# A change to a kernel

A Trainium2 kernel in raw Bass. Each change is traced through the code before it is run; then its result is given, and at the end why.

## The inputs

From the reference program:

~~~python
D_MODEL = 1024
BATCH = 1
SEQ = 512
DEPTH = 1
CHUNK = 64
Q_BLOCK = 128
CONV_DIM = D_MODEL // 2
CONV_WIDTH = 3
N_HEADS = 8
NOPE_DIM = 64
ROPE_DIM = 32
V_DIM = 64
Q_LORA = 384
KV_LORA = 256
ROPE_THETA = 10000.0
D_FF = 2816
PLE_DIM = 256
EPS = 1e-6
QK_DIM = NOPE_DIM + ROPE_DIM
SPLIT_SIZES = (CONV_DIM, CONV_DIM, CONV_DIM, Q_LORA, KV_LORA, ROPE_DIM, D_MODEL, D_MODEL)
N_IN = CONV_DIM * 3 + Q_LORA + KV_LORA + ROPE_DIM + 2 * D_MODEL
DEPTH_2 = 2
N_MIXERS = 3
EXPAND = 2
D_INNER = EXPAND * D_MODEL
GLA_HEADS = 4
GLA_DK = D_MODEL // GLA_HEADS
GLA_DV = D_INNER // GLA_HEADS
GLA_RANK = 16
GLA_GATE_NORM = 16.0
GLA_CHUNK = 64
DSA_HEADS = 16
DSA_HEAD_DIM = D_INNER // DSA_HEADS
IDX_HEADS = 8
IDX_DIM = 64
TOPK_MAX = 256
ATTN_SCALE = DSA_HEAD_DIM ** -0.5
INDEX_SCALE = (IDX_HEADS ** -0.5) * (IDX_DIM ** -0.5)
CONV_WIDTH_2 = 31
ROPE_THETA_2 = 500000.0
DSA_ROT_DIM = DSA_HEAD_DIM // 4
IDX_ROT_DIM = IDX_DIM // 4
ALPHA = (2 * DEPTH_2) ** 0.25
NORM_EPS = 1e-5
def setup_inputs(seed=0):
    out = dict(first_inputs(seed))
    for name, value in second_inputs(seed + 1).items():
        if name != "x":
            out[name + "_2"] = value
    return out
def setup_inputs(seed=0):
    import zlib
    import numpy as np
    out = dict(_drawn_inputs(seed))
    spreads = {}
    factors = {'g_q_lat': 8.0,
     'g_kv_lat': 7.359,
     'b_ffn_conv': 7.149,
     'gla_b_a_2': 7.194,
     'gla_gn_g_2': 8.0}
    for name, (base, spread) in spreads.items():
        noise = np.random.default_rng([zlib.crc32(name.encode()), seed]).standard_normal(out[name].shape)
        drawn = base * np.exp(spread * noise) if base else spread * noise
        out[name] = __import__('jax').numpy.asarray(drawn.astype(out[name].dtype))
    for name, factor in factors.items():
        out[name] = (out[name] * factor).astype(out[name].dtype)
    return out
~~~

## The kernel

This version passes the check below. Parts that the changes do not touch are left out, as marked.

~~~python
import numpy as np
from contextlib import ExitStack
import concourse.bass as bass
from concourse import mybir
F32 = mybir.dt.float32
F32R = mybir.dt.float32r
I32 = mybir.dt.int32
U32 = mybir.dt.uint32
ACT = mybir.ActivationFunctionType
ALU = mybir.AluOpType
P = 128
T = 512
QT = T // P
D = 1024
KD = D // P
# ... lines 16 to 20 left out
JF = DFF // P
# ... lines 22 to 27 left out
GH, GDK, GDV, GRANK = 4, 256, 512, 16
# ... lines 29 to 39 left out
STAGES = [("lat", 6), ("attn", NH + 3 * JC + 2), ("mix", 3 * KD), ("wo", KD), ("res1", 1),
          ("up0", 2 * HJ), ("down0", 12), ("up1", 2 * HJ), ("down1", 12),
          ("res2", 1), ("ple1", KD),
          ("gla_a", 6), ("gla", 16 * GH - 4), ("ln1", 2), ("ple2", KD),
          ("idx", 7), ("dsa", 3 * DH),
          ("ln2", 2), ("ple3", KD)]
U0 = {}
_n = 0
for _name, _count in STAGES:
    U0[_name] = _n
# ... lines 50 to 61 left out
ATTN_ACT = [("qf", 1), ("kh", 1), ("e1", 0), ("e0", 0), ("e2", 0), ("qh", 1), ("n0", 0), ("n1", 0), ("cy0", 0), ("h1", 0), ("h0", 0),
            ("n2", 0), ("e0", 1), ("e1", 1), ("e3", 0), ("h2", 0), ("n3", 0), ("h3", 0), ("n1", 1), ("qf", 2), ("e3", 1), ("chi", 0),
            ("e2", 1), ("n3", 1), ("n0", 1), ("h1", 1), ("oh", 0), ("h0", 1), ("n2", 1), ("kh", 2), ("h3", 1), ("h2", 1), ("qh", 2),
# ... lines 65 to 73 left out
def gla_set(kind, p):
    if kind == "g":
        return [f"g{b}_{p}" for b in GLA_BLOCKS]
    return [f"{x}_{p}" for x in {"v": ("v0", "v1", "v2", "v3"), "k": ("q0", "k0", "q1", "k1"), "y": ("y0", "y1", "y2", "y3")}[kind]]
# ... lines 78 to 95 left out
DSA_ACT = [("qf", 1), ("h3", -1), ("h2", -1), ("e0", 0), ("e1", 0), ("n0", 0), ("e3", 0), ("n1", 0), ("h0", 0), ("oh", -1),
           ("n3", 0), ("qh", 1), ("e2", 0), ("h1", 0), ("n2", 0), ("z", 0)]
# ... lines 98 to 115 left out
CONST_COLS = [("ident", P), ("ones", T), ("mla_bias", T), ("causal", T), ("tri", P), ("reset", T),
# ... lines 117 to 126 left out
    def __init__(self, sem, names, n=1):
        self.sem, self.names, self.n = sem, names, n
# ... lines 129 to 132 left out
    def at(self, name, i=0):
        return i * self.per + (self.credit + self.names.index(name) + 1)
    def done(self, ins, name):
        assert self.names[self.next] == name, (self.names[self.next], name)
        self.next = (self.next + 1) % self.per
        ins.then_inc(self.sem, 1)
# ... lines 139 to 144 left out
def build(nc, ins, out):
    ctx = ExitStack()
    with ctx:
# ... lines 148 to 159 left out
        ebuf = eb[:, 0:8, :]
        fbuf = eb[:, 8:16, :]
        r2 = sb("r2", [P, 32 * T], F32R)
        fx = sb("fx", [P, 12, T], F32)
# ... lines 164 to 168 left out
        ps = [ctx.enter_context(nc.psum_tensor(f"bank{b}", [P, T], F32)) for b in range(8)]
# ... lines 170 to 174 left out
        ident, ones = const("ident"), const("ones")[:, 0:P]
        rs, acc, sq = fx[:, 0, :], fx[:, 1, :], fx[:, 2, :]
        def pair(at, n, x=r2):
# ... lines 178 to 194 left out
        p_hi, p_lo = pair(24, 2)
# ... lines 196 to 206 left out
        def gate_tile(n):
            return h[:, n] if n < KD else ebuf[:, n - KD]
# ... lines 209 to 244 left out
        split_ready = sem("split_ready")
        unit_done = sem("unit_done")
# ... lines 247 to 254 left out
        S = {}
        def stage(name, n, act, dve, pe):
            S[name] = {"act": Steps(sem(f"act_{name}"), act, n), "dve": Steps(sem(f"dve_{name}"), dve, n),
                       "pe": Steps(sem(f"pe_{name}"), pe, n)}
        M8 = range(KD)
        stage("start", 1,
              [f"{a}{m}" for m in M8 for a in ("hi", "sq")] + ["sqrt", "sin", "abs"],
              [f"{a}{m}" for m in M8 for a in ("lo", "acc") if (a, m) != ("acc", 0)]
# ... lines 263 to 265 left out
        stage("lat", 1,
              [f"sq{b}" for b in LB[:4]] + ["sqrt_q", "sq4", "hi0", "hi1", "hi2", "sqrt_kv", "hi3", "hi4", "cos"],
# ... lines 268 to 271 left out
        stage("attn", 1,
# ... lines 273 to 276 left out
        stage("mix", KD // 2,
              sum([[f"sa{x}", f"sb{x}", f"hi{x}"] for x in "ab"], []),
              sum([[f"{a}{x}" for a in ("ga", "gb", "ma", "mb", "mx", "lo")] for x in "ab"], []), [])
        stage("wo", 1, ["ph0", "ph1"] + [f"{a}{m}" for m in range(KD - 1) for a in ("f", "sq")] + [f"sq{KD - 1}", f"f{KD - 1}"],
              ["pl0", "pl1"] + [f"v{m}" for m in range(1, KD - 1)], [])
        stage("res1", 1, ["e0", "sqrt", "e1", "hi0", "e2", "e3", "hi1"]
              + [x for m in range(0, KD, 2) for x in ([f"hi{m}", f"hi{m + 1}"] if m else []) + [f"{a}{m + n}" for n in range(2) for a in ("k", "sq")]]
              + ["sqrt2", "row2"],
              ["rs"] + [x for m in range(0, KD, 2) for x in [f"{a}{m + n}" for n in range(2) for a in ("sc", "h")] + [f"lo{m}", f"lo{m + 1}"]] + ["rs2"],
              ["e0", "sum", "e1", "root", "e2"] + [f"r{m}" for m in M8] + ["row2"])
        for half in (0, 1):
            stage(f"up{half}", HJ, ["g0", "ge", "v0", "hi"],
                  ["g", "g1", "g2", "v", "v1", "v2", "pr", "lo"], [])
            if half == 0:
                stage("rope", 1, ["sin", "abs", "cos", "ph0", "ph1"],
                      ["pos", "ang0", "ang1", "turn", "whole", "red1", "red2", "red3", "clip", "quarter", "sin0", "sin1", "pl0", "pl1"], [])
                stage("down0", 2, [f"f{m}" for m in range(4)], [], [])
            else:
                stage("down1", 1, [f"sq{m}" for m in M8],
                      ["f0", "f1", "v1"] + [f"{a}{m}" for m in range(2, KD - 2) for a in "fv"] + [f"f{KD - 2}", f"v{KD - 2}", f"f{KD - 1}"], [])
        def res_pairs(first, later):
# ... lines 298 to 310 stand in the diff
        def gla_keys_act(b, p):
            return gla_names(p, f"x{b}kt", f"h{b}kt", *[f"x{b}s{j}" for j in range(QT)])
        def gla_queries_act(b, p):
            return gla_names(p, f"h{b}ks", *[f"x{b}j{j}" for j in range(QT)])
        def gla_scan_dve(b, p):
            return gla_names(p, f"s64{b}", f"sgl{b}", f"ne{b}", f"po{b}")
# ... lines 317 to 324 left out
        gla_dve = (gla_names(0, "g0", "g1") + gla_scan_dve(0, 0) + gla_names(0, *[f"g{m}" for m in range(2, KD)], "m0qt", "l0qt", "m0kt", "l0kt", "m0ks", "l0ks")
# ... lines 326 to 328 left out
        for p in range(GH):
# ... lines 330 to 353 left out
            OUT, Y = [f"o{b}" for b in GLA_BLOCKS], [f"y{m}" for m in M8 if m % 2 == 0]
# ... lines 355 to 361 left out
        stage("gla", 1, gla_act, gla_dve, gla_pe)
        def ln_stage(name):
            stage(name, 1, ["ph0", "ph1", "s2n"] + [f"sq{m}" for m in M8] + [f"e{m}" for m in range(4)] + ["sqrt", "e4", "e5", "hi0", "e6", "hi1", "e7", "h0", "h1"]
                  + [f"{a}{m}" for m in range(2, KD) for a in ("hi", "h")],
                  ["pl0", "pl1", "y0", "y1", "s1", "y2", "s2", "c0", "y3", "s3", "c1", "v1", "y4", "s4", "c2", "v2", "c3", "y5", "s5", "v3", "c4",
                   "y6", "s6", "v4", "c5", "v5", "c6", "y7", "c7", "v6", "mu", "dl", "dd", "var", "rs", "a0", "a1", "b0", "b1"]
                  + [x for m in M8 for x in [f"lo{m}"] + ([f"a{m + 2}", f"b{m + 2}"] if m < KD - 2 else [])],
                  ["y0", "y2", "row", "part", "y4", "y6", "e0", "e1", "total", "e2", "squares", "e4", "e5", "mean", "root", "e6"])
        def ple_stage(name, t):
            first = ["g0", "g1", "hi0", "g2", "hi1", "t0", "g3", "hi2", "t1", "hi3", "t2", "t3"]
            late = [x for m in range(4, KD) for x in (f"g{m}", f"hi{m}", f"t{m}")]
            if t:
                stage(name, 1, first + late,
                      [x for m in range(4) for x in [f"e{m}"] + ([f"lo{m - 1}"] if m else []) + [f"h{m}"]] + ["lo3"]
                      + [x for m in range(4, KD) for x in (f"e{m}", f"h{m}", f"lo{m}")], [])
            else:
                stage(name, 1, [f"g{m}" for m in M8], [f"{a}{m}" for m in M8 for a in ("e", "h")], [])
        ln_stage("ln1")
# ... lines 380 to 386 left out
        for g, (n, first, end, tiles) in enumerate(index_groups()):
# ... lines 388 to 393 left out
        stage("idx", 1, idx_act, idx_dve + ["ca2", "ca3"]
# ... lines 395 to 401 left out
        stage("dsa", 1, dsa_act,
# ... lines 403 to 406 left out
        ORDER = ["start", "lat", "attn", "mix", "wo", "res1", "up0", "rope", "down0", "up1", "down1", "res2",
                 "ple1", "res3", "gla_a", "gla", "ln1", "ple2", "idx", "dsa", "ln2", "ple3"]
        value_rows, weight_rows = fx[:, 2, :], fx[0:IH, 1, :]
        LN_BANKS = {"ln1": (4, 5, 6, 3), "ln2": (5, 6, 7, 2)}
# ... lines 411 to 424 left out
        def enter(eng, who, name, others=("act", "dve", "pe"), after=None, drained=True):
            k = ORDER.index(name)
            if k:
                before = S[after or ORDER[k - 1]][who]
# ... lines 429 to 433 left out
            mine = S[name][who]
            eng.sem_inc(mine.sem, mine.credit)
            for other in others:
                if other != who:
                    eng.wait_ge(S[name][other].sem, S[name][other].credit)
            return S[name]["act"], S[name]["dve"], S[name]["pe"]
        block = ctx.enter_context(nc.Block())
        @block.sync
        def _(sp):
# ... lines 443 to 485 left out
            for i, name in enumerate(("positions", "positions_2")):
# ... lines 487 to 497 left out
            gla_first, gla_rounds = U0["gla"] // RAW, U0["ln1"] // RAW
# ... lines 499 to 537 left out
            end = S[ORDER[-1]]
            for m in M8:
# ... lines 540 to 588 left out
        def _(pe):
            def split_mm(o, ah, al, bh, bl, start, stop, skip=False):
                pe.matmul(o, ah, bh, start=start, stop=False, skip_group_check=skip)
                pe.matmul(o, ah, bl, start=False, stop=False, skip_group_check=skip)
                return pe.matmul(o, al, bh, start=False, stop=stop, skip_group_check=skip)
            def blocks(o, s, kbs, xh, xl, stop=True, start=True):
                for n, (kb, k) in enumerate(kbs):
# ... lines 596 to 601 left out
            def full_sum(bank, x=acc):
                return pe.matmul(ps[bank][:, :], ones, x, start=True, stop=True)
            def row_sum(bank, column, *tiles):
                for t in range(QT):
                    for n, x in enumerate(tiles):
                        mm = pe.matmul(ps[bank][:, column + t:column + t + 1], x[:, t * P:(t + 1) * P], ones[:, 0:1],
# ... lines 608 to 613 left out
            def blockwise(u0, before, units=range(4)):
                d = S[before]["dve"]
# ... lines 616 to 635 left out
            z.done(row_sum(4, 0, acc), "sum_q")
# ... lines 637 to 800 left out
            mix_d = S["mix"]["dve"]
# ... lines 802 to 804 left out
            for m in range(KD):
                u = U0["wo"] + m
                pe.wait_ge(split_ready, u + 1)
                if m >= 2:
                    pe.wait_ge(a.sem, a.at(f"sq{m - 2}"))
# ... lines 810 to 815 left out
            def ple_part(name, m, bank, xh, xl):
                z, u = S[name]["pe"], U0[name]
# ... lines 818 to 828 left out
            pe.wait_ge(wo_a.sem, wo_a.at(f"sq{KD - 1}"))
            z.done(row_sum(5, 0, acc, fx[:, 11, :]), "sum")
# ... lines 831 to 836 left out
            def square_row(m):
                pe.wait_ge(a.sem, a.at(f"sq{m}"))
                x = fx[:, (2, 11)[m % 2], :]
                for t in range(QT):
                    mm = pe.matmul(ps[5][:, t:t + 1], x[:, t * P:(t + 1) * P], ones[:, 0:1], start=m == 0 and t == 0, stop=m == KD - 1,
                                   skip_group_check=True)
# ... lines 843 to 865 left out
            pe.wait_ge(a.sem, a.at(f"sq{KD - 2}"))
# ... lines 867 to 871 left out
            for half in (0, 1):
# ... lines 873 to 875 left out
                if half:
                    for n in range(2):
                        unit(u + n, (u + n) % 2, 4 + n)
                    with pe.Fori(0, (HJ - 1) // 2) as i:
                        for e in range(2):
                            blk = i * 2 + (1 + e)
                            for n, x in enumerate("gv"):
                                pe.wait_ge(d.sem, d.at("pr" if x == "g" else "lo", blk - 2))
                                unit(blk * 2 + (u + n), (u + n) % 2, (4 if e else 6) + n)
                else:
# ... lines 886 to 890 left out
                    for blk in range(4, HJ):
                        for n, x in enumerate("gv"):
# ... lines 893 to 897 left out
                up_d = S[f"up{half}"]["dve"]
# ... lines 899 to 956 left out
            rope_d = S["rope"]["dve"]
            pe.wait_ge(rope_d.sem, rope_d.at("pl1"))
            pe.wait_ge(down_d.sem, down_d.at(f"f{KD - 2}"))
            ple_part("res2", 4, 2, p_hi, p_lo)
            pe.wait_ge(down_d.sem, down_d.at(f"v{KD - 2}"))
            pe.wait_ge(down_a.sem, down_a.at(f"sq{KD - 1}"))
            z.done(row_sum(5, 0, acc, fx[:, 11, :]), "sum")
            ple_part("res2", 5, 3, p_hi, p_lo)
            pe.wait_ge(d.sem, d.at("rs"))
            z.done(row(ps[6], ln_column(4)), "root")
            for m in (2, 3):
                pe.wait_ge(a.sem, a.at(f"e{m + 2}"))
                ple_part("res2", m + 4, m, p_hi, p_lo)
            enter(pe, "pe", "ple1", ())
            res_blockwise(U0["ple1"], a, d, True)
            for m in range(4, KD):
# ... lines 973 to 990 stand in the diff
            res_blockwise(u, res3_a, res3_d, False, range(3))
            pe.wait_ge(split_ready, u + 4)
            blocks(ps[4][:, :], (u + 3) % 2, [(k, k) for k in range(KD - 2)], op_hi, op_lo, stop=False)
            pe.wait_ge(res3_d.sem, res3_d.at(f"lo{KD - 1}"))
            blocks(ps[4][:, :], (u + 3) % 2, [(k, k) for k in range(KD - 2, KD)], op_hi, op_lo, start=False).then_inc(unit_done, 1)
            res_blockwise(u + 1, res3_a, res3_d, False, range(3, 4))
# ... lines 997 to 1000 left out
                mm = pe.matmul(ps[4 + (m + 1) % 4][:, :], w_hi[0:rank_rows, (u + 5) % 2, m], ga_hi[0:rank_rows, 0], start=True, stop=True)
                if m < KD - 1:
                    z.done(mm, f"a{m}")
                else:
                    mm.then_inc(unit_done, 1)
            qt_h, kt_h, ks_h = ga_hi[:, 0], ga_hi[:, 1], ga_hi[:, 2]
            qt_l, kt_l, ks_l = ga_lo[:, 0], ga_lo[:, 1], ga_lo[:, 2]
            qj_h, qj_l = ga_hi[:, 3:5].rearrange("p k t -> p (k t)"), ga_lo[:, 3:5].rearrange("p k t -> p (k t)")
            ath, atl = at_hi.rearrange("p k t -> p (k t)"), at_lo.rearrange("p k t -> p (k t)")
            gla_d = d
            a, d, z = enter(pe, "pe", "gla", ())
            def gla_gate(b, p):
                if p == 0:
                    pe.wait_ge(gla_d.sem, gla_d.at(f"mn{4 + (3, 0, 1, 2).index(b)}"))
                    bank = 4 + (b + 2) % 4
                else:
                    bank = b
                    if p < GH - 1:
                        pe.wait_ge(a.sem, a.at(f"{('k0', 'q1', 'k1', 'q0')[b]}c_{p + 1}"))
# ... lines 1020 to 1022 left out
                        pe.wait_ge(d.sem, d.at(f"vl3_{p}"))
                u = gla_unit(f"g{b}_{p}")
                unit(u, u % 2, bank)
            def gla_values(c, p):
                u = gla_unit(f"v{c}_{p}")
                pe.wait_ge(split_ready, u + 1)
                for t in range(QT):
                    if c == 0:
                        if p:
                            pe.wait_ge(a.sem, a.at(f"{('k0', 'q1', 'k1', 'q0')[t]}c_{p}"))
                        if p >= 2:
                            pe.wait_ge(a.sem, a.at(f"z{t}_{p - 1}"))
                    for kk in range(2):
                        k = 2 * c + kk
                        wh = w_hi[:, u % 2, 4 * kk:4 * kk + 4].rearrange("p k n -> p (k n)")
                        wl = w_lo[:, u % 2, 4 * kk:4 * kk + 4].rearrange("p k n -> p (k n)")
                        mm = split_mm(ps[t][:, :], op_hi[:, k, t * P:(t + 1) * P], op_lo[:, k, t * P:(t + 1) * P],
                                      wh, wl, k == 0, k == KD - 1)
                mm.then_inc(unit_done, 1)
# ... lines 1042 to 1080 left out
            def gla_project(p, first=0, end=KD):
                oh, ol = gla_gated_out(p)
                name = "" if p == GH - 1 else f"_{p}"
                stage = S["ln1" if p == GH - 1 else "gla"]
                yd, yz = stage["dve"], stage["pe"]
                for m in range(first, end):
                    if p == GH - 1 and m == 3:
                        first_mean("ln1")
# ... lines 1089 to 1113 left out
            def first_mean(name):
                d, z = S[name]["dve"], S[name]["pe"]
# ... lines 1116 to 1118 left out
            def ln_rows(name):
                a, d, z = S[name]["act"], S[name]["dve"], S[name]["pe"]
                def project(m):
# ... lines 1122 to 1129 left out
                    mm = blocks(ps[m % 3][:, :], (U0[name] + c) % 2, [(2 * (m % 4) + n, n) for n in range(2)], p_hi, p_lo)
# ... lines 1131 to 1153 left out
            def ln_blockwise(u0, name):
                a, d = S[name]["act"], S[name]["dve"]
# ... lines 1156 to 1215 left out
            enter(pe, "pe", "ln1", (), drained=False)
# ... lines 1217 to 1223 left out
            ln_rows("ln1")
            ple_tail("ple2", "ln1")
            before_a, before = S["ple2"]["act"], S["ple2"]["dve"]
# ... lines 1227 to 1257 left out
            for g, (gate, first, end, tiles) in enumerate(index_groups()):
# ... lines 1259 to 1280 left out
            ln_d, ln_z = S["ln2"]["dve"], S["ln2"]["pe"]
# ... lines 1282 to 1398 left out
        def sweep(sqs):
            return lambda n: fx[:, sqs[n % 2], :]
        @block.scalar
        def _(act):
            def hi(steps, name, o, i_):
                steps.done(act.activation(o, i_, ACT.Copy), name)
            def root(steps, name, o, bank, n, eps):
                steps.done(act.activation(o, ps[bank][:, :], ACT.Sqrt, bias=const(eps), scale=1.0 / n), name)
# ... lines 1407 to 1413 left out
            def split_p(a, k, o=p_hi):
# ... lines 1415 to 1417 left out
            def proj_out(name, m, bank):
                a, z = S[name]["act"], S[name]["pe"]
# ... lines 1420 to 1423 left out
                hi(a, f"e{m}", ebuf[:, m, :], ps[bank][:, :])
# ... lines 1425 to 1428 left out
            sqs = sweep((2, 11))
            for m in M8:
                act.wait_ge(x_in[m // 2] if m else x_first, 16)
                a.done(act.activation(op_hi[:, m], h[:, m], ACT.Copy, scale=gcol("g_mix_pre", m)), f"hi{m}")
                if m >= 3:
                    act.wait_ge(d.sem, d.at(f"acc{m - 2}"))
                a.done(act.activation(sqs(m) if m else ps[7][:, :], h[:, m], ACT.Square), f"sq{m}")
# ... lines 1436 to 1442 left out
            def latent_square(b):
# ... lines 1444 to 1447 left out
                a.done(act.activation(o, fx[:, 3 + b, :], ACT.Square), f"sq{b}")
            def latent_root(name, column, n):
                act.wait_ge(z.sem, z.at(f"sum_{name}"))
                a.done(act.activation(column, ps[4][:, 0:QT], ACT.Sqrt, bias=const("eps"), scale=1.0 / n), f"sqrt_{name}")
# ... lines 1452 to 1490 left out
            def mla_exp(q, n):
                act.wait_ge(d.sem, d.at(f"m{q}_{n}"))
                p = mla_probs(q)
                a.done(act.activation(p, p, ACT.Exp, bias=st[:, 40 + q:41 + q], scale=-1.0, accum_out=st[:, 44 + q:45 + q]), f"e{q}_{n}")
            def mla_normalise(q, n):
                act.wait_ge(d.sem, d.at(f"r{0 if q < 2 else q}_{n}"))
                p = mla_probs(q)
                a.done(act.activation(p, p, ACT.Copy, scale=st[:, 48 + q:49 + q]), f"n{q}_{n}")
# ... lines 1499 to 1516 left out
            for p in range(NH // 2):
# ... lines 1518 to 1529 left out
                a.done(act.activation(conv_y, conv_c, ACT.Copy, scale=gcol("conv_a_w", p + 2 * JC)), f"cy0_{p}")
# ... lines 1531 to 1558 left out
            with act.Fori(0, KD // 2) as i:
                for m, x in enumerate("ab"):
                    for n, g in enumerate(("a", "b")):
# ... lines 1562 to 1570 left out
            def wo_out(m):
                a.done(act.activation(fbuf[:, m], ps[m % 2][:, :], ACT.Copy), f"f{m}")
            def wo_square(m):
                if m >= 2:
                    act.wait_ge(d.sem, d.at(f"v{max(m - 2, 1)}"))
                a.done(act.activation(sqs(m), ps[m % 2][:, :], ACT.Square), f"sq{m}")
# ... lines 1577 to 1584 left out
            def res1_high(m):
                act.wait_ge(d.sem, d.at(f"h{m}"))
                a.done(act.activation(op_hi[:, m], res_tile(m), ACT.Copy, scale=gcol("g_ffn_pre", m)), f"hi{m}")
            def res1_keep(m):
                act.wait_ge(d.sem, d.at(f"lo{m}"))
                a.done(act.activation(h[:, m], res_tile(m), ACT.Copy), f"k{m}")
                if m >= 2:
                    act.wait_ge(z.sem, z.at(f"r{m - 2}"))
                a.done(act.activation(sqs(m), res_tile(m), ACT.Square), f"sq{m}")
            proj_out("res1", 0, 2)
            act.wait_ge(z.sem, z.at("sum"))
            a.done(act.activation(ln_column(4), ps[5][:, 0:QT], ACT.Sqrt, bias=const("eps"), scale=1.0 / D), "sqrt")
# ... lines 1597 to 1609 left out
            a.done(act.activation(ln_column(3), ps[5][:, 0:QT], ACT.Sqrt, bias=const("eps"), scale=1.0 / D), "sqrt2")
            act.wait_ge(z.sem, z.at("row2"))
            hi(a, "row2", rs, ps[6][:, :])
            for half in (0, 1):
                name = f"up{half}"
                a, d, z = enter(act, "act", name)
                def ffn_block(i, banks):
                    for n, x in enumerate("gv"):
# ... lines 1618 to 1621 left out
                        a.done(act.activation(fx[:, 5 + n, :], ps[banks + n][:, :], ACT.Identity, bias=gcol("b_ffn_conv", blk),
                                              scale=gcol("conv_ffn_w", blk + 4 * JF)), f"{x}0")
                        if n == 0:
                            act.wait_ge(d.sem, d.at("g2", i))
# ... lines 1626 to 1640 left out
                if half == 0:
                    for i in range(2):
                        for m in range(4):
                            act.wait_ge(unit_done, i * 6 + (U0[name] + 3 * (m // 2) + 2 + m % 2))
                            a.done(act.activation(fbuf[:, 4 * i + m], ps[m][:, :], ACT.Copy), f"f{m}")
                            if i == 0 and m == 2:
                                ra, rd = S["rope"]["act"], S["rope"]["dve"]
# ... lines 1648 to 1656 left out
                else:
                    load_roots()
                    for m in M8:
# ... lines 1660 to 1662 left out
                        a.done(act.activation(sqs(m), fbuf[:, m], ACT.Square), f"sq{m}")
            def res_root(bank):
                act.wait_ge(z.sem, z.at("sum"))
                a.done(act.activation(ln_column(4), ps[bank][:, 0:QT], ACT.Sqrt, bias=const("eps"), scale=1.0 / D), "sqrt")
# ... lines 1667 to 1669 left out
            def res2_keep(m):
                act.wait_ge(d.sem, d.at(f"lo{m}"))
                a.done(act.activation(h[:, m], res_tile(m), ACT.Copy), f"k{m}")
# ... lines 1673 to 1687 left out
            a, d, z = enter(act, "act", "ple1", ())
            def ple1_sigmoid(m):
                act.wait_ge(unit_done, U0["ple1"] + max(m, 3) + 1)
                a.done(act.activation(ps[m][:, :], ps[m][:, :], ACT.Sigmoid), f"g{m}")
            def ple1_square(m):
                act.wait_ge(d.sem, d.at(f"e{m}"))
                if m >= 2:
                    act.wait_ge(d.sem, d.at(f"v{max(m - 2, 1)}"))
                a.done(act.activation(sqs(m), ebuf[:, m], ACT.Square), f"sq{m}")
            ple1_sigmoid(0)
            ple1_sigmoid(1)
            ple1_square(0)
            ple1_sigmoid(2)
            ple1_square(1)
            ple1_sigmoid(3)
            ple1_square(2)
# ... lines 1704 to 1710 stand in the diff
                a.done(act.activation(fbuf[:, m], last_tile(m), ACT.Copy, scale=ALPHA), f"t{m}")
            a, d, z = enter(act, "act", "res3", ())
            res_root(4)
            for m in range(0, KD, 2):
                res_high(m, last_tile)
                res_high(m + 1, last_tile)
                res3_scaled(m)
                res3_scaled(m + 1)
            a, d, z = enter(act, "act", "gla_a")
            load_p(ins["p_2"][0:2])
# ... lines 1721 to 1735 stand in the diff
                    a.done(act.activation(ebuf[:, m], ebuf[:, m], ACT.Exp, scale=-1.0), f"ex{m}")
                for m in some:
                    act.wait_ge(a.sem, a.at(f"ex{m}"))
                    a.done(act.activation(ebuf[:, m], ebuf[:, m], ACT.Ln, bias=const("one")), f"ln{m}")
            g64, gl = fx[:, 3, :], fx[:, 4, :]
            ex, tm = fx[:, 5:7, :].rearrange("p k t -> p (k t)"), fx[:, 7:9, :].rearrange("p k t -> p (k t)")
# ... lines 1742 to 1745 left out
            def gla_copy_out(n, p):
                if p >= GH:
                    return
                c = QK.index(n)
                act.wait_ge(unit_done, gla_unit(f"{n}_{p}") + 1)
                act.wait_ge(d.sem, d.at(f"m{n[1]}{'j3' if n[0] == 'q' else 'ks'}_{p - 1}"))
                a.done(act.activation(h[:, c], ps[(3, 1, 0, 2)[c]][:, :], ACT.Copy, scale=GDK ** -0.5 if c < 2 else 1.0), f"{n}c_{p}")
# ... lines 1753 to 1760 left out
            def gla_query_decay(b, p):
# ... lines 1762 to 1764 left out
                a.done(act.activation(ex[:, 0:T], g64, ACT.Exp, scale=inv), f"x{b}qt_{p}")
# ... lines 1766 to 1774 left out
            def gla_key_decay(b, p):
# ... lines 1776 to 1778 left out
                a.done(act.activation(ex[:, 0:T], g64, ACT.Exp, scale=-inv), f"x{b}kt_{p}")
            def gla_key_high(b, p):
# ... lines 1781 to 1784 left out
                for j in range(QT):
                    t = slice(j * P, (j + 1) * P)
                    a.done(act.activation(ex[:, t], gl[:, t], ACT.Exp, scale=-inv, bias=st[:, 8 * b + 4 + j:8 * b + 5 + j]), f"x{b}s{j}_{p}")
            def gla_state_high(b, p):
# ... lines 1789 to 1792 left out
                for j in range(QT):
                    q0, n = q_span(j)
                    a.done(act.activation(ex[:, q0:q0 + n], gl[:, T - n:T], ACT.Exp, scale=inv, bias=st[:, 8 * b + j:8 * b + j + 1]), f"x{b}j{j}_{p}")
# ... lines 1796 to 1813 left out
            def gla_squares(p):
                for n, b in enumerate(GLA_BLOCKS):
# ... lines 1816 to 1896 left out
            def layer_norm(name, k, n):
                a, d, z = enter(act, "act", name, ())
                def project_out(m):
# ... lines 1900 to 1903 left out
                    hi(a, f"e{m}", ebuf[:, m, :], ps[m % 3][:, :])
# ... lines 1905 to 1913 left out
                a.done(act.activation(ln_column(0), ps[LN_BANKS[name][3]][:, 0:QT], ACT.Copy, scale=1.0 / (2 * P)), "s2n")
                for m in M8:
# ... lines 1916 to 1918 left out
                    a.done(act.activation(ln_square(m), ln_centred(m), ACT.Square), f"sq{m}")
# ... lines 1920 to 1934 left out
            layer_norm("ln1", 2, 0)
# ... lines 1936 to 1942 left out
            def ple_scaled(m):
                act.wait_ge(d.sem, d.at(f"lo{m}"))
                a.done(act.activation(fbuf[:, m], ps[m][:, :], ACT.Copy, scale=ALPHA), f"t{m}")
# ... lines 1946 to 1964 left out
            for b in range(5):
                if b == 3:
                    act.wait_ge(unit_done, u + 5)
                    a.done(act.activation(weight_rows, ps[INDEX_BANKS[4]][ID:ID + IH, :], ACT.Copy, scale=INDEX_SCALE), "wf")
                act.wait_ge(d.sem, d.at(f"qa{b}"))
                bank = ps[INDEX_BANKS[b]]
                for n, rows in enumerate(half_rows):
# ... lines 1972 to 1982 left out
            for g, (gate, first, end, tiles) in enumerate(index_groups()):
# ... lines 1984 to 2009 left out
            def dsa_exp(q, n):
                act.wait_ge(d.sem, d.at(f"m{q}_{n}"))
                p = dsa_probs(q)
                a.done(act.activation(p, p, ACT.Exp, bias=st[:, 40 + q:41 + q], scale=-1.0, accum_out=st[:, 44 + q:45 + q]), f"e{q}_{n}")
            def dsa_normalise(q, n):
                act.wait_ge(d.sem, d.at(f"r{0 if q < 2 else q}_{n}"))
                p = dsa_probs(q)
                a.done(act.activation(p, p, ACT.Copy, scale=st[:, 48 + q:49 + q]), f"n{q}_{n}")
# ... lines 2018 to 2061 left out
            for m in M8:
                ple_sigmoid("ple3", m)
        @block.vector
        def _(dve):
            def lo(steps, name, o, src, high):
                steps.done(dve.tensor_tensor(o, src, high.bitcast(F32), ALU.subtract), name)
            def mul(steps, name, o, x, y):
                steps.done(dve.tensor_tensor(o, x, y, ALU.mult), name)
# ... lines 2070 to 2073 left out
            def sync(steps, name, i=0):
                dve.wait_ge(steps.sem, steps.at(name, i))
            def at(tile, i):
                return tile[:, bass.ds(i, 1), :].rearrange("p a t -> p (a t)")
            def accumulate(steps, name, first, s, total=acc):
# ... lines 2079 to 2087 left out
            def rotate(steps, step, n, i, f, tmp, table, rows, half):
# ... lines 2089 to 2093 left out
                elif step == "qc":
                    sync(steps, f"sw{n}", i)
                    mul(steps, f"qc{n}", f[rows, :], f[rows, :], rope_cos[rows, table, :])
                elif step == "ss":
                    mul(steps, f"ss{n}", tmp[rows, :], tmp[rows, :], rope_sin[rows, table, :])
# ... lines 2099 to 2101 left out
            def angles(d, ang, turns, pos, tables):
                sync(d, "pos")
                for n, t in enumerate(tables):
# ... lines 2105 to 2111 left out
                for n, part in enumerate(TURN):
# ... lines 2113 to 2118 left out
            def signed(d, tables):
                for n, t in enumerate(tables):
# ... lines 2121 to 2124 left out
            sqs = sweep((2, 11))
            for m in M8:
                sync(a, f"hi{m}")
                stt(d, f"lo{m}", op_lo[:, m], h[:, m], gcol("g_mix_pre", m), op_hi[:, m].bitcast(F32), ALU.mult, ALU.subtract)
                if m:
                    sync(a, f"sq{m}")
                    if m > 1:
                        sync(d, f"acc{m - 1}")
                    add(d, f"acc{m}", acc if m == KD - 1 else ps[7][:, :], ps[7][:, :], sqs(m))
# ... lines 2134 to 2141 left out
            def scaled(b):
                dve.wait_ge(unit_done, U0["lat"] + max(b, 3) + 1)
                mul(d, f"z{b}" if b < 5 else "kr", lat[:, b] if b < 5 else fx[:, 8, :], ps[b if b < 4 else b + 1][:, :], rs)
# ... lines 2145 to 2154 left out
            sync(S["start"]["dve"], "rs")
            for b in LB[:3]:
                scaled(b)
            for b in (1, 2):
                sync(a, f"sq{b}")
                if b == 2:
                    sync(d, "acc1")
                add(d, f"acc{b}", acc if b == 2 else ps[7][:, :], ps[7][:, :], fx[:, (2, 11)[b - 1], :])
            scaled(3)
            quarter(S["start"]["act"], d, fx[:, 10:11, :])
# ... lines 2165 to 2187 left out
            mul(d, "swap_sin", tmp, tmp, rope_sin[:, 0, :])
            sync(a, "cos")
            mul(d, "kr_cos", kr, kr, rope_cos[:, 0, :])
            sync(d, "kr_cos")
            add(d, "kr_rot", kr, kr, tmp)
            mul(d, "rs2", rs_square, rs, rs)
# ... lines 2194 to 2216 left out
            def mla_mask(q, n):
# ... lines 2218 to 2221 left out
                d.done(dve.tensor_tensor_reduce(out=mla_probs(q), in0=ps[3 + q % 2][:, 0:P * (q + 1)],
                                                in1=const("mla_bias")[:, T - P * (q + 1):T], scale=-MLA_SCALE,
# ... lines 2224 to 2240 left out
            def conv_scaled(step, j):
# ... lines 2242 to 2247 left out
                mul(d, f"{step}_{j}", {"ct": conv_a, "cc": conv_c, "cb": conv_b}[step], ps[1 + n % 2][:, :],
# ... lines 2249 to 2266 left out
            for p in range(NH // 2):
# ... lines 2268 to 2294 left out
                mul(d, f"cya_{p}", conv_y, conv_y, conv_b)
# ... lines 2296 to 2314 left out
            def mix_column(i, m, x, gate_a, gate_b, both):
                u = i * 6 + U0["mix"]
                ga, gb = fx[:, 3 + 2 * m, :], fx[:, 4 + 2 * m, :]
                dve.wait_ge(unit_done, u + gate_a)
                mul(d, f"ga{x}", ga, ps[4 * m][:, :], rs)
                dve.wait_ge(unit_done, u + gate_b)
                mul(d, f"gb{x}", gb, ps[4 * m + 1][:, :], rs)
                dve.wait_ge(unit_done, u + both)
                sync(a, f"sa{x}", i)
                mul(d, f"ma{x}", ga, ps[4 * m + 2][:, :], ga)
                sync(a, f"sb{x}", i)
                mul(d, f"mb{x}", gb, ps[4 * m + 3][:, :], gb)
# ... lines 2327 to 2332 left out
            with dve.Fori(1, KD // 2) as i:
                for m, x in enumerate("ab"):
                    mix_column(i, m, x, 3 * m + 1, 3 * m + 2, 3 * m + 3)
            def split_p(a, d, o_hi=p_hi, o_lo=p_lo):
# ... lines 2337 to 2341 left out
            for m in range(1, KD - 1):
                sync(a, f"sq{m}")
                if m > 1:
                    sync(d, f"v{m - 1}")
                add(d, f"v{m}", ps[3][:, :] if m < KD - 2 else acc, sqs(m), sqs(0) if m == 1 else ps[3][:, :])
            a, d, z = enter(dve, "dve", "res1", ())
            def res1_sum(m):
                if m >= 2:
                    sync(a, f"sq{m - 2}")
# ... lines 2351 to 2366 left out
            for half in (0, 1):
                name = f"up{half}"
                a, d, z = enter(dve, "dve", name)
                def ffn_block(i, ready, banks):
                    for n, x in enumerate("gv"):
# ... lines 2372 to 2374 left out
                        mul(d, x, c[:, :], c[:, :], rs)
# ... lines 2376 to 2379 left out
                    sync(d, "v2", i)
                    sync(a, "ge", i)
                    prod = ps[banks + 1][:, :]
                    mul(d, "pr", prod, ps[banks][:, :], fx[:, 6, :])
# ... lines 2384 to 2404 left out
                if half:
# ... lines 2406 to 2408 left out
                    def down_squares(m):
                        sync(a, f"sq{m}")
                        if m > 1:
                            sync(d, f"v{m - 1}")
                        add(d, f"v{m}", ps[6][:, :] if m < KD - 2 else acc, sqs(m), sqs(0) if m == 1 else ps[6][:, :])
# ... lines 2414 to 2436 left out
            a, d, z = enter(dve, "dve", "ple1", ())
            def ple1_gated(m):
                sync(a, f"g{m}")
                mul(d, f"e{m}", ebuf[:, m], ps[m][:, :], ebuf[:, m])
            def ple1_squares(m):
                sync(a, f"sq{m}")
                if m > 1:
                    sync(d, f"v{m - 1}")
                add(d, f"v{m}", ps[0][:, :] if m < KD - 2 else acc, sqs(m), sqs(0) if m == 1 else ps[0][:, :])
            ple1_gated(0)
            ple1_gated(1)
            ple1_gated(2)
            ple1_squares(1)
            ple1_gated(3)
            ple1_squares(2)
            ple1_squares(3)
            for m in range(4, KD - 1):
# ... lines 2454 to 2459 stand in the diff
            sync(z, "root")
            for m in range(0, KD, 2):
                res_sum(m, ebuf, "g_ple_post", ps[5][:, :], last_tile, "t")
                res_sum(m + 1, ebuf, "g_ple_post", ps[5][:, :], last_tile, "t")
                res_low(m, last_tile)
                res_low(m + 1, last_tile)
            a, d, z = enter(dve, "dve", "gla_a")
# ... lines 2467 to 2469 left out
            sync(a, "ah1")
# ... lines 2471 to 2475 left out
            for m in M8:
                sync(a, f"ab{m}")
                d.done(dve.tensor_scalar(gate_low(m), ps[4 + (m + 1) % 4][:, :], gcol("gla_b_a_2", m), 0.0, ALU.add, ALU.min), f"mn{m}")
            gate_a, gate_d = a, d
            g64, gl = fx[:, 3, :], fx[:, 4, :]
            ex, tm = fx[:, 5:7, :].rearrange("p k t -> p (k t)"), fx[:, 7:9, :].rearrange("p k t -> p (k t)")
# ... lines 2482 to 2484 left out
            def gla_log_gate(m):
                sync(gate_a, f"ln{m}")
                sync(gate_d, f"mn{m}")
                d.done(dve.tensor_tensor(ebuf[:, m], gate_low(m), ebuf[:, m], ALU.subtract), f"g{m}_0")
            def gla_scans(b, p):
                if p >= GH:
                    return
                g = ebuf[:, 2 * p + b]
# ... lines 2493 to 2498 left out
                d.done(dve.tensor_tensor_scan(gl, const("ones"), g, 0.0, ALU.mult, ALU.add), f"sgl{b}_{p}")
# ... lines 2500 to 2503 left out
            def gla_decayed(b, n, p):
# ... lines 2505 to 2516 left out
                mul(d, f"m{b}{name}_{p}", tm[:, 0:T], h[:, b if n == 0 else 2 + b], ex[:, 0:T])
# ... lines 2518 to 2523 left out
            def gla_across(b, p):
# ... lines 2525 to 2527 left out
                for j in range(QT):
                    q0, n = q_span(j)
                    sync(a, f"x{b}j{j}_{p}")
                    mul(d, f"m{b}j{j}_{p}", tm[:, q0:q0 + n], h[:, b, T - n:T], ex[:, q0:q0 + n])
# ... lines 2532 to 2558 left out
            def gla_square_sums(p):
                for n, b in enumerate(GLA_BLOCKS):
# ... lines 2561 to 2571 left out
            def gla_normalised(b, p):
                sync(d, f"ors_{p}")
                sync(d, f"on{b}_{p}")
                mul(d, f"oz{b}_{p}", gla_tile(b), gla_tile(b), rs)
# ... lines 2576 to 2686 left out
            def layer_norm(name, k, ready, bank):
# ... lines 2688 to 2702 left out
                def centre(m):
                    sync(z, "row")
                    sync(d, f"y{m}")
                    if m >= 2:
                        sync(a, f"sq{m - 2}")
                    stt(d, f"c{m}", ln_centred(m), mean, -1.0 / (2 * P), fbuf[:, m], ALU.mult, ALU.add)
                def square_up(m):
                    sync(a, f"sq{m}")
# ... lines 2711 to 2749 left out
                mul(d, "dd", off, off, off)
# ... lines 2751 to 2772 left out
                for m in M8:
# ... lines 2774 to 2777 left out
            layer_norm("ln1", 0, lambda m: gla_unit(f"y{m // 2}_{GH - 1}"), lambda m: (7, 0, 1, 2)[m % 4])
            a, d, z = enter(dve, "dve", "ple2")
            def ple_gated(m):
                sync(a, f"g{m}")
                mul(d, f"e{m}", ps[m][:, :], ps[m][:, :], ebuf[:, m])
# ... lines 2783 to 2804 left out
            def index_rotate(b, rows, table, half):
# ... lines 2806 to 2810 left out
                mul(d, f"ss{b}", sine, x, rope_sin[rows, table, :])
# ... lines 2812 to 2814 left out
                mul(d, f"qc{b}", x, x, rope_cos[rows, table, :])
# ... lines 2816 to 2823 left out
            for n, rows in enumerate(half_rows):
# ... lines 2825 to 2853 left out
            for g, (gate, first, end, tiles) in enumerate(index_groups()):
# ... lines 2855 to 2885 left out
            def dsa_mask(q, n):
# ... lines 2887 to 2889 left out
                d.done(dve.tensor_tensor_reduce(out=dsa_probs(q), in0=ps[3 + q % 2][:, 0:P * (q + 1)], in1=bias, scale=-DSA_SCALE,
# ... lines 2891 to 2902 left out
            for s in range(-3, DH):
# ... lines 2904 to 2927 left out
                if turned:
                    sync(z, f"o_{s + 1}")
                    mul(d, f"oz_{s + 1}", oz_from(s + 1), ps[7][:, :], gate_tile(s + 1))
# ... lines 2931 to 2952 left out
        at = 0
# ... lines 2954 to 2962 left out
        for at, c, n in pieces:
# ... lines 2964 to 3110 left out
~~~

## The check

Each version is built for the chip and then run in the instruction-level simulator with its race detector on. The run must end, and the outputs must be finite and agree with the reference within bounds. A version can fail by a data race, a semaphore race, a deadlock, NaN or inf, wrong values, a read of memory that it has not written, or a refusal by the build. The simulator fills memory that was never written with NaN and refuses most reads of bytes that still belong to an earlier tile.

## Change 1, to the kernel above

~~~diff
--- before.py
+++ after.py
@@ -298,13 +298,13 @@
             return [x for m in range(0, KD, 2) for x in [f"{a}{m + n}" for n in range(2) for a in first] + [f"{later}{m}", f"{later}{m + 1}"]]
         stage("res2", 1, ["e4", "sqrt", "e5", "hi0", "e6", "e7", "hi1", "k0", "k1"] + res_pairs(["hi"], "k")[4:],
               ["rs"] + res_pairs(["sc", "h"], "lo"), ["e4", "sum", "e5", "root", "e6"])
-        stage("ple1", 1, ["g0", "g1", "sq0", "g2", "sq1", "g3", "sq2", "sq3"] + [f"{a}{m}" for m in range(4, KD) for a in ("g", "sq")],
-              ["e0", "e1", "e2", "v1", "e3", "v2", "v3"] + [f"{a}{m}" for m in range(4, KD - 1) for a in "ev"] + [f"e{KD - 1}"], [])
+        stage("ple1", 1, ["g0", "g1", "sq0", "g2", "sq1", "g3", "sq2", "sq3"] + [f"{a}{m}" for m in range(4, KD) for a in ("g", "sq")][:-1],
+              ["e0", "e1", "e2", "v1", "e3", "v2", "v3"] + [f"{a}{m}" for m in range(4, KD - 1) for a in "ev"] + [f"e{KD - 1}", f"sq{KD - 1}"], [])
         stage("res3", 1, ["sqrt"] + res_pairs(["hi"], "t"), ["rs"] + res_pairs(["sc", "h"], "lo"), ["sum", "root"])
         QK = ["q0", "q1", "k0", "k1"]
         rank_rows = 96
         gla_low_unit, gla_up_unit = U0["gla_a"] + 3, U0["gla_a"] + 5
-        stage("gla_a", 1, ["ah0", "ah1"] + QK + [f"ab{m}" for m in M8] + ["ex0", "ex1", "ln0", "ln1"] + [f"{a}{m}" for a in ("ex", "ln") for m in range(2, KD)],
+        stage("gla_a", 1, ["ah0", "ah1"] + [f"ab{m}" for m in M8] + QK + ["ex0", "ex1", "ln0", "ln1"] + [f"{a}{m}" for a in ("ex", "ln") for m in range(2, KD)],
               ["zero_at", "al", "w_lo", "w_hi"] + [f"mn{m}" for m in M8], [f"a{m}" for m in range(KD - 1)])
         def gla_names(p, *names):
             return [f"{x}_{p}" for x in names if 0 <= p < GH]
@@ -973,18 +973,23 @@
                 if m in (4, 7):
                     pe.wait_ge(a.sem, a.at("k6" if m == 4 else "k7"))
                 unit(U0["ple1"] + m, m % 2, m)
-            ple_a, ple_d = S["ple1"]["act"], S["ple1"]["dve"]
+            def keep_pace(count):
+                for n in range(count):
+                    pe.matmul(ps[2][:, :], p_hi[:, 0, 0:P], p_hi[:, 0], start=True, stop=True)
+            ple_d = S["ple1"]["dve"]
             a, d, z = enter(pe, "pe", "res3", (), drained=False)
             pe.wait_ge(ple_d.sem, ple_d.at(f"v{KD - 2}"))
-            for n, x in enumerate((acc, fx[:, 11, :])):
-                if n:
-                    pe.wait_ge(ple_a.sem, ple_a.at(f"sq{KD - 1}"))
-                for t in range(QT):
-                    mm = pe.matmul(ps[4][:, t:t + 1], x[:, t * P:(t + 1) * P], ones[:, 0:1], start=n == 0 and t == 0, stop=n == 1,
-                                   skip_group_check=True)
+            for t in range(QT):
+                pe.matmul(ps[4][:, t:t + 1], acc[:, t * P:(t + 1) * P], ones[:, 0:1], start=t == 0, stop=False, skip_group_check=True)
+            keep_pace(5)
+            pe.wait_ge(ple_d.sem, ple_d.at(f"sq{KD - 1}"))
+            for t in range(QT):
+                mm = pe.matmul(ps[4][:, t:t + 1], fx[:, 11, t * P:(t + 1) * P], ones[:, 0:1], start=False, stop=True, skip_group_check=True)
             z.done(mm, "sum")
+            keep_pace(2)
             pe.wait_ge(d.sem, d.at("rs"))
             z.done(row(ps[5], ln_column(4)), "root")
+            keep_pace(8)
             res3_a, res3_d = a, d
             a, d, z = enter(pe, "pe", "gla_a", ())
             u = U0["gla_a"]
@@ -1704,7 +1709,8 @@
             ple1_square(3)
             for m in range(4, KD):
                 ple1_sigmoid(m)
-                ple1_square(m)
+                if m < KD - 1:
+                    ple1_square(m)
             load_roots()
             def res3_scaled(m):
                 act.wait_ge(d.sem, d.at(f"lo{m}"))
@@ -1721,15 +1727,14 @@
             act.wait_ge(unit_done, gla_low_unit + 1)
             for n in range(2):
                 hi(a, f"ah{n}", ga_hi[32 * n:32 * n + 32, 0], ps[4][0:32, :])
-            act.wait_ge(unit_done, U0["gla_a"] + 5)
-            for c, n in enumerate(QK):
-                a.done(act.activation(h[:, c], ps[c][:, :], ACT.Copy, scale=GDK ** -0.5 if c < 2 else 1.0), n)
             for m in M8:
                 if m < KD - 1:
                     act.wait_ge(z.sem, z.at(f"a{m}"))
                 else:
                     act.wait_ge(unit_done, U0["gla_a"] + 6)
                 a.done(act.activation(ebuf[:, m], ps[4 + (m + 1) % 4][:, :], ACT.Abs, bias=gcol("gla_b_a_2", m)), f"ab{m}")
+            for c, n in enumerate(QK):
+                a.done(act.activation(h[:, c], ps[c][:, :], ACT.Copy, scale=GDK ** -0.5 if c < 2 else 1.0), n)
             for some in (range(2), range(2, KD)):
                 for m in some:
                     act.wait_ge(a.sem, a.at(f"ab{m}"))
@@ -2454,6 +2459,8 @@
                 ple1_gated(m)
                 ple1_squares(m)
             ple1_gated(KD - 1)
+            sync(d, f"e{KD - 1}")
+            mul(d, f"sq{KD - 1}", sqs(KD - 1), ebuf[:, KD - 1], ebuf[:, KD - 1])
             a, d, z = enter(dve, "dve", "res3", ())
             sync(a, "sqrt")
             d.done(dve.reciprocal(ln_column(4), ln_column(4)), "rs")
~~~

### Trace

1. The hunks, in order.
- Stage list "ple1": ACT loses `sq7`; DVE gains `sq7` after `e7`.
- Stage list "gla_a": in the ACT list, `QK` moves behind `ab0..ab7`.
- PE res3: `keep_pace` is added, with matmuls from `p_hi[:, 0]` into `ps[2]`, 5, 2 and 8 times. The sum into `ps[4]` is split in two loops, and the second waits on DVE `sq7` in place of ACT `sq7`.
- ACT ple1: `ple1_square(7)` goes.
- ACT gla_a: `wait_ge(unit_done, U0["gla_a"] + 5)` goes, and the four copies out of `ps[0..3]` into `h[:, 0..3]` move behind the `ab` loop.
- DVE ple1: a sync on `e7`, then `mul` of `ebuf[:, 7]` by itself into `sqs(7)` = `fx[:, 11, :]`.

2. Do the names match the issue order? ACT ple1: the list ends `g6, sq6, g7` after `[:-1]`, and the loop for m = 4..7 issues g4, sq4, g5, sq5, g6, sq6, g7. DVE ends e6, v6, e7, sq7, and the code issues `ple1_gated(7)` and then the mul. ACT gla_a: ah0, ah1, ab0..ab7, q0, q1, k0, k1, ex0, ex1, as listed. The assertion in `done` holds on all three.

3. Is `fx[:, 11, :]` free when DVE writes `sq7`? Its last content is `sq5`, read by `v5`. `v6` is issued only after `sync(d, "v5")`, and the mul is later on the same queue, so v5 has finished. `v6` itself reads `sqs(6)` = `fx[:, 2, :]` and `ps[0]`, and writes `acc`, so nothing overlaps. The operand `ebuf[:, 7]` is written by `e7`, and a same-engine read after write needs a semaphore according to the Trainium skill's VectorE page; `sync(d, f"e{KD - 1}")` supplies it. Both inputs are one SBUF tile, hence one quadrant. Legal and ordered.

4. PE sum. First loop: `acc` is ready by the wait on `v6`. t = 0 has start=True and clears the bits of bank 4; t = 1, 2, 3 then overwrite their columns. Second loop: start=False adds onto columns 0..3 after the wait on DVE `sq7`. The `keep_pace` matmuls between them start a group in bank 2 and clear only that bank, so the partial sums in bank 4 survive. The old tenant of bank 4 was read by `e4`, counted before `v6`. The values are right.

5. Does `keep_pace` meet another user of bank 2? `g2` works in place there and `e2` reads it, and both precede `v6` through the DVE count. The next printed writer is `res_blockwise(u, ..., range(3))` on the same PE queue, where matmuls complete in order. ACT and DVE users of bank 2 during res3 would be in `last_tile`, whose definition is left out. The blockwise projection fills its banks while later tiles are still being formed, which speaks against a tile in bank 2. The operand `p_hi[:, 0]` was filled by the rope stage before ple1, is F32R on both sides, and gives 128 by 512 into one bank.

6. Who may overwrite `p_hi` during `keep_pace(8)`? None of those matmuls increments anything, and `enter` for gla_a does a `sem_inc` on the sequencer, which is no completion signal. DVE `zero_at` and ACT `load_p` follow entry to gla_a. The layout of `at_hi` and the target of `load_p` are left out, so whether they touch tile 24 of `r2` cannot be settled here. It remains possible and unproven.

7. Now the removed wait in gla_a. Are the data in `ps[0..3]` complete before the copies? At m = 7, ACT waits for `unit_done` of `U0["gla_a"] + 6`, which is above +5, and the copies come after. The producer side is covered.

8. Does PE need a QK copy before it can issue the `a{m}` matmuls? They use banks 4 + (m+1)%4: m = 0 bank 5, m = 3 bank 4, m = 7 bank 4. None touches banks 0..3. The waits in front of them (lines 997 to 1000) are left out. A wait there on a QK name would now be a cycle, but nothing printed shows one, and the bank reuse for m ≥ 4 calls for `mn{m-4}`.

9. What frees banks 0..3 for the next writer? The next stage on PE is entered by `enter(pe, "pe", "gla", ())`, which waits on no other engine's entry in the printed part. The value units write `split_mm(ps[t][:, :], ...)` for t = 0..3. Their guards are:
`if c == 0: if p: pe.wait_ge(a.sem, a.at(f"{('k0', 'q1', 'k1', 'q0')[t]}c_{p}"))`, and a second one for p >= 2.
For p = 1, t = 0 the wait is on `k0c_1`, and a late head such as p = 3, t = 3 waits on `q0c_3` and also `z3_2`. For p = 0 there is only `split_ready`, a weight signal.

10. What gave p = 0 its order before? `gla_gate(b, 0)` waits on `mn{4 + index}`: b = 3 waits mn4, b = 0 mn5, b = 1 mn6, b = 2 mn7. DVE `mn{m}` does `sync(a, f"ab{m}")`. In the old ACT order the count for `ab4` included q0, q1, k0, k1, so mn4 proved that all four copies had read their banks. The same held if values came ahead of the gates, given a bank wait on `mn` inside the `a{m}` loop.

11. The new counts: within ACT gla_a, ah0 = 1, ah1 = 2, ab0..ab7 = 3..10, q0 = 11, q1 = 12, k0 = 13, k1 = 14 (plus credit). `mn7` needs only 10. When PE passes the gate on mn7, ACT may still be in the copy of `ps[0]`, with `ps[3]` unread. PE may then issue `v0_0` with start=True into `ps[0]`, then `ps[1]`, `ps[2]`, `ps[3]`. No printed chain runs from `k1` to that matmul.

12. Could another dependency close it? `h[:, 0..3]` readers on DVE, such as `m0qt_0`, lie after ln0 and g0, hence after k1. A PE score matmul placed before the values would inherit that. The PE calling sequence is left out. The absence of a p = 0 guard beside explicit guards for p ≥ 1 shows that the first head leaned on the old ACT order. If the gap is real, PE writes a bank that ACT reads: an unordered access and also a bank × quadrant collision.

13. The other readers of the moved copies: `ex0` and `ln` come after QK on ACT, and DVE `g0_0` syncs on `ln0`, so `h` is written before the decay products read it, up to their unseen waits.

14. Weighing. The square on DVE and the split sum hold. `keep_pace` leaves an unresolved question over `p_hi`. The strongest finding is the lost order between the ACT copies of `ps[0..3]` in gla_a and PE's first value matmuls of gla: the mn → ab chain no longer covers them. The forecast is a data race on those banks, with a remaining chance that an unseen wait covers it.

Verdict before the run: it fails with a data race (chance of passing: 27 in 100).

### Result

The version failed with a data race.

~~~text
PsumBankConflict: PSUM bank conflict (core 0): PE WRITE(bank0) and the earlier Activation READ(bank0) both use PSUM bank 0, partitions 0-31, and nothing orders them: the earlier instruction is Activation instruction #429 and engine PE is only synchronized with Activation instructions through #428.
Prior Instruction I-10358 : ACT Activation out=[dt.float32@h_set:[[4096, 128], [1, 512]]] in=[dt.float32@bank0_set:[[512, 128], [1, 512]], 0, 0.0625, 0] func=ActivationFunctionType.Copy  update:S[act_gla_a]++1
Current Instruction I-4450 :  PE Matmult wait:S[split_ready]>=149 out=[dt.float32@bank0_set:[[512, 128], [1, 512]]] in=[dt.float32r@w_hi_set:[[2048, 128], [1, 512]], dt.float32r@op_hi_set:[[4096, 128], [1, 128]]] start_tensor_calc=True stop_tensor_calc=False tile_size=(128, 128) tile_position=(0, 0) 
~~~

## Trying a fix

Steps 9 to 11 found it. Activation #429 is the `q0` copy out of bank 0 (scale 0.0625); PE, synchronized through #428, reaches `v0_0` first. Each first-head value write to `ps[t]` needs the gla_a count of `QK[t]`, leaving the ACT order intact.

~~~diff
--- before.py
+++ after.py
@@ -1036,4 +1036,6 @@
                         if p:
                             pe.wait_ge(a.sem, a.at(f"{('k0', 'q1', 'k1', 'q0')[t]}c_{p}"))
+                        else:
+                            pe.wait_ge(S["gla_a"]["act"].sem, S["gla_a"]["act"].at(QK[t]))
                         if p >= 2:
                             pe.wait_ge(a.sem, a.at(f"z{t}_{p - 1}"))
~~~

Copy c reads `ps[c]`, and the value matmul for t now waits for `QK[t]`, so all four banks are read before they are overwritten. The copies wait only for `unit_done` of gla_a, which PE has already issued, so no cycle arises. No increment or name moves. What remains is a hidden fault, such as a later writer of `p_hi` or a left-out user of these banks; that seems the smaller risk. Chance of passing: 86 in 100.

The patched version passed the check.

The race on bank 0 is gone and no second fault showed, in a run that was not on a chip. The patch cures the fault: each first-head value write waits for the copy that reads its bank, and the gates stay free of the copies. The message does not say that PE "reaches `v0_0` first": it names the `q0` copy as the earlier instruction and says that nothing orders the two. "The copies wait only for `unit_done`" is too narrow: they also stand behind `z.at(f"a{m}")` for m = 0 to 6. The three other waits were not tested alone.

## Why change 1 failed

The Trainium skill's PSUM page gives the rule: the chip does not arbitrate between a TensorE write and a ScalarE read in one bank and quadrant. It raises an error and can spoil the read, and a write that lands earlier loses the query tile. Before the change the copies stood ahead of `ab0`, so any first-head gate, through `mn{m}`, proved them done. Whether the timing meets on a chip was not tried.

The trace in hindsight. Steps 9 to 11 decided it and hold. Step 12 rested on left-out calling lines; the failing run settles that no hidden wait covers bank 0. The printed loop over `t` has no wait for p = 0 after that matmul, so banks 1 to 3 were open too. Step 5 inferred that `last_tile` avoids bank 2, step 8 guessed the `mn{m-4}` waits, and step 6 left `p_hi` under `keep_pace(8)` open. The patched version keeps those lines and passes, so the checker has no objection to them; that settles nothing about the chip.

To carry over. When reads move later within an engine's step order, find the next writer of each bank or tile that they read and recount every wait that reached those reads only through a later step of the same semaphore.
